# A change to a kernel

A Trainium2 kernel in Tile. Each change is traced through the code before it is run; then its result is given, and at the end why.

## The inputs

From the reference program:

~~~python
D_MODEL = 1024
BATCH = 1
SEQ = 512
DEPTH = 1
N_HEADS_A = 8
HEAD_DIM = 64
N_KV_GROUPS = 2
Q_PER_GROUP = N_HEADS_A // N_KV_GROUPS
D_ATTN = N_HEADS_A * HEAD_DIM
D_KV = N_KV_GROUPS * HEAD_DIM
CMP_BLOCK = 32
CMP_STRIDE = 16
CMP_HIDDEN = 256
SLC_BLOCK = 64
N_SELECT = 16
N_LOCAL = 2
WINDOW = 512
Q_CHUNK = 128
ATTN_SCALE = HEAD_DIM ** -0.5
NEG = -1e30
FORCE_SCORE = 1e4
D_RNN = D_MODEL
N_RNN_BLOCKS = 16
RNN_BLOCK = D_RNN // N_RNN_BLOCKS
CONV_WIDTH = 4
LRU_C = 8.0
D_FF = 4 * D_MODEL
EPS = 1e-6
IN_SIZES = (D_ATTN, D_KV, D_KV, D_KV, D_KV, D_KV, D_KV, N_HEADS_A * 3, D_RNN, D_RNN, D_MODEL, D_MODEL)
IN_SPLITS = tuple(int(v) for v in np.cumsum(IN_SIZES)[:-1])
D_IN = int(sum(IN_SIZES))
kernel_name = "hybrid_nsa_rglru_gated_block"
~~~

The reference program's inputs, by name, type and shape:

~~~text
x: float32 [1, 512, 1024]
norm1_w: float32 [1, 1024]
w_in: float32 [1, 1024, 5400]
cmp_pos_k: float32 [1, 32, 64]
cmp_pos_v: float32 [1, 32, 64]
cmp_k_w1: float32 [1, 2048, 256]
cmp_k_w2: float32 [1, 256, 64]
cmp_v_w1: float32 [1, 2048, 256]
cmp_v_w2: float32 [1, 256, 64]
conv_w: float32 [1, 4, 1024]
conv_b: float32 [1, 1024]
lru_w_a: float32 [1, 16, 64, 64]
lru_b_a: float32 [1, 1024]
lru_w_i: float32 [1, 16, 64, 64]
lru_b_i: float32 [1, 1024]
lru_lambda: float32 [1, 1024]
w_up_attn: float32 [1, 512, 1024]
w_up_rnn: float32 [1, 1024, 1024]
w_out: float32 [1, 1024, 1024]
norm2_w: float32 [1, 1024]
mlp_w1: float32 [1, 1024, 4096]
mlp_w2: float32 [1, 4096, 1024]
final_norm_w: float32 [1024]
~~~

## The kernel

This version passes the check below.

~~~python
from contextlib import ExitStack
import concourse.bass as bass
import concourse.tile as tile
from concourse import mybir
from concourse._compat import with_exitstack
F32 = mybir.dt.float32
F32R = mybir.dt.float32r
BF16 = mybir.dt.bfloat16
NW = 10
AF = mybir.ActivationFunctionType
OP = mybir.AluOpType
AX = mybir.AxisListType
P = 128
S = 512
D = 1024
KD = D // P
NH = 8
NG = 2
DH = 64
NT = S // P
NCB = 32
EPS = 1e-6
ASC = DH ** -0.5
NEG = -1e30
FT = 32
CDF = 1
NTMP = 13
NWARM = 10
DMA_AHEAD = 5
CONV_AHEAD = 2
AV_LAG = 2
PORD = (1, 5, 6, 2, 7, 4, 3)
PLAST = (1, 5, 6, 2, 7, 4, 3)
SDVE = (15, 103)
PW = (1, 5, 6, 2, 7, 4, 3)
UORD = (0, 4, 1, 5, 2, 6, 3, 7)
WLO = "dd" * 14
HSEQ = "0PP1PP2PP3P"
TD = 2
QL = 6
YPOOL = (0,)
ML = 6
KLP = "dp"
QLP = "dd"
HLO = "dd"
ELO = "dd" * 7
LLO = "dd" * 14
PARTS = 2
MID = "kvSTcccccccc"
HPT = "mm"
HQD = 4
KPD = 3
XLO = "pd"
XHI = "ad"
XA, XB = 4, 20
XSTEP = 2
XN = 3
SCT = "av"
CDEL = 0
CLO = "ppdd" * 4
GSTEP = (2,) * 16
VEC = {}
_o = 0
for _n, _w in (("n1", 8), ("n2", 8), ("cw", 32), ("cb", 8), ("ba", 8), ("bi", 8), ("lam", 8)):
    VEC[_n] = (_o, _o + _w)
    _o += _w
NVEC = _o
RORDER = [(0, 0)] + [x for c in range(1, 8) for x in ((0, c), (1, c - 1))] + [(1, 7)]
@with_exitstack
def kernel_body(ctx: ExitStack, tc: tile.TileContext, a, out: bass.AP):
    nc = tc.nc
    pe, act, dve, pool, sp = nc.tensor, nc.scalar, nc.vector, nc.gpsimd, nc.sync
    const = ctx.enter_context(tc.tile_pool(name="const", bufs=1))
    ring = ctx.enter_context(tc.tile_pool(name="ring", bufs=1))
    wpool = ctx.enter_context(tc.tile_pool(name="wpool", bufs=3))
    tmp = ctx.enter_context(tc.tile_pool(name="tmp", bufs=NTMP))
    small = ctx.enter_context(tc.tile_pool(name="small", bufs=4))
    psum = ctx.enter_context(tc.tile_pool(name="psum", bufs=2, space=bass.MemoryType.PSUM))
    ctx.enter_context(tc.manual_schedule(engines={nc.tensor.engine, nc.sync.engine}))
    def f(x):
        return x.bitcast(F32)
    RING = {"X": 16, "A": 8, "B": 8, "R": 16, "T": 8}
    def rt(tag, name, dt=F32):
        return ring.tile([P, S], dt, name=name, tag=tag, bufs=RING[tag])
    def tt(name, shape=None, dt=F32):
        return tmp.tile(shape or [P, S], dt, name=name, tag="tmp")
    def wt(name, dt=F32R):
        return wpool.tile([P, 1024], dt, name=name, tag="w", bufs=NW)
    def pt(tag, name, shape=None):
        return psum.tile(shape or [P, S], F32, name=name, tag=tag)
    def st(name, shape):
        return small.tile(shape, F32, name=name)
    warm = const.tile([P, S], BF16, name="warm")
    dve.memset(warm, 0.0)
    tiny = const.tile([P, 1], F32, name="tiny")
    dve.memset(tiny, 0.0)
    act.activation(tiny, tiny, AF.Exp)
    wps = pt("av", "warm_ps")
    for _ in range(NWARM):
        pe.matmul(wps, lhsT=warm[:, 0:P], rhs=warm, start=True, stop=True)
    vec = const.tile([P, NVEC], F32, name="vec")
    sp.dma_start(vec, a["vec"])
    def v(n, c, k=1):
        o = VEC[n][0] + c * k
        return vec[:, o:o + k]
    jobs = []
    def job(src, n=1024, lo="dd", hi="aa"):
        jobs.append((src, n, lo + hi))
    for t in range(4):
        job(None)
    job(a["wz"][0])
    job(a["wz"][1])
    VK = ((0, 3), (3, 6), (6, 8))
    for k0, k1 in VK:
        job(a["wv"][:, k0 * 280:k1 * 280], (k1 - k0) * 280)
    job(a["wz"][2])
    job(a["wz"][3])
    mid = {"g": [a["wz"][t] for t in range(20, 36)], "c": [a["cw1"][c] for c in range(8)]}
    for x in MID:
        if x in mid:
            job(mid[x].pop(0), lo=CLO[2 * (7 - len(mid["c"])):][:2] if x == "c" else "dd")
    for w in mid["g"]:
        job(w)
    tail = [a["wz"][4 + 2 * c + kind] for kind, c in RORDER] + [a["wua"][n] for n in range(4)]
    for n, w in enumerate(tail):
        if XA <= n < XB:
            job(w, lo=XLO, hi=XHI)
        else:
            job(w)
    for j in UORD:
        job(a["wur"][j])
    WHEAD = len(jobs)
    for n, p in enumerate(PW):
        for u in range(2):
            jobs.append((("w", p, u), 1024, WLO[4 * n + 2 * u:][:2] + "aa"))
    CH = [[2 * n, 2 * n + 1] for n in range(6)] + [[12, 13, 14, 15]]
    NC = len(CH)
    CH = dict(enumerate(CH), w=[100, 101, 102, 103])
    units = ["h0", "h1", "h2", "h3"]
    for n in range(NC - 1):
        prods = list(PORD)
        units += [(n, prods.pop(0), 0) if x == "P" else f"h{4 * n + 4 + int(x)}" for x in HSEQ]
    units += [f"h{b}" for b in range(FT - 4, FT)]
    units += [(NC - 1, p, u) for p in PLAST for u in range(2)]
    LHEAD = len(jobs) + len(units) - 14
    for n, x in enumerate(units):
        if isinstance(x, str):
            job(a["w1"][int(x[1:])], lo=HLO)
        elif x[0] < NC - 1:
            jobs.append((x, 1024, ELO[2 * PORD.index(x[1]):][:2] + "aa"))
        else:
            jobs.append((x, 1024, LLO[2 * (n - len(units) + 14):][:2] + "aa"))
    raws, convs = {}, {}
    nxt = {"dma": 0, "conv": 0, "use": 0}
    def dma_to(i):
        while nxt["dma"] <= min(i, len(jobs) - 1):
            n = nxt["dma"]
            src, w, _ = jobs[n]
            if isinstance(src, tuple):
                if src[0] == NC - 1 and PLAST.index(src[1]) == 2 and nxt["use"] <= LHEAD:
                    break
                if src[0] == "w" and PW.index(src[1]) == 2 and nxt["use"] <= WHEAD:
                    break
                p_dma(*src)
                nxt["dma"] += 1
                continue
            if n >= 4:
                hi = wt("whi")
                pool.dma_start(hi[:, :w], src)
                raws[n] = hi
                nxt["dma"] += 1
                continue
            r = wt("wraw", F32)
            raws[n] = r
            if n < 4:
                for h in range(2):
                    k = 2 * n + h
                    sp.dma_start(xT[k], a["xT"][k])
                    sp.dma_start(r[:, h * S:(h + 1) * S], a["wq"][k])
            nxt["dma"] += 1
    def split(hi, lo, src, eng="d", he="a"):
        if he == "a":
            act.copy(hi, src)
        else:
            dve.tensor_copy(hi, src)
        (pool if eng == "p" else dve).tensor_tensor(lo, src, f(hi), op=OP.subtract)
    def conv_to(i, parts=1):
        while nxt["conv"] <= min(i, len(jobs) - 1):
            n = nxt["conv"]
            src, w, eng = jobs[n]
            dma_to(n)
            if not isinstance(src, tuple):
                hi, lo = raws[n], wt("wlo")
                act.activation(lo[:, :w], f(hi[:, :w]), AF.Copy, scale=-1.0)
                pool.dma_start(lo[:, :w], src, accum_op=OP.add)
                convs[n] = (hi, lo)
            else:
                hi = wt("whi")
                lo = wt("wlo")
                q = -(-w // (2 * parts)) * 2
                for m in range(parts):
                    sl = slice(m * q, min(w, (m + 1) * q))
                    if isinstance(jobs[n][0], tuple):
                        fn = lambda hi=hi, lo=lo, sl=sl, n=n, eng=eng, m=m: p_conv(jobs[n][0], m, hi[:, sl], lo[:, sl], eng[m])
                    else:
                        fn = lambda hi=hi, lo=lo, sl=sl, n=n, eng=eng, m=m: split(hi[:, sl], lo[:, sl], raws[n][:, sl], eng[m % 2], eng[2 + m % 2])
                    if m == 0:
                        fn()
                    else:
                        defer(m, fn)
                convs[n] = (hi, lo)
            nxt["conv"] += 1
    RPOS = {0: [(0, 0)], 1: [(0, 1)], 2: [(1, 1)], 3: [(1, 0)]}
    RW = {0: [(0, 0)], 1: [(0, 1)], 2: [(1, 1), (1, 0)]}
    if PW[1] == 2:
        RW = {0: [(0, 0)], 1: [(1, 0)], 2: [(0, 1), (1, 1)]}
    RLAST = {0: [(0, 0)], 1: [(0, 1)], 2: [(1, 1), (1, 0)]}
    BUSE = {1: (0, 0), 5: (0, 0), 6: (0, 0), 7: (0, 1), 2: (1, 0), 4: (0, 0), 3: (1, 1)}
    PREP = {5: ((0, 0), (0, 1), (0, 0)), 6: ((0, 0), (1, 1), (0, 0)), 7: ((0, 1), (1, 1), (0, 1)),
            4: ((0, 0), (1, 0), (0, 0))}
    AFTER = {1: (5,), 5: (6, 7), 6: (4,)}
    braw = {}
    def p_dma(n, prod, u):
        last = n == NC - 1
        pos = (PW if n == "w" else PLAST if last else PORD).index(prod)
        prs = CH[n][2 * u:2 * u + 2]
        if n == "w":
            if pos == 2 and u == 0:
                for x, y in RW[2][::-1] if RW[2][0] == (1, 1) else RW[2]:
                    for pr in CH[n]:
                        braw[pr, x, y] = rt("R", f"braw{pr}_{x}{y}")
            for x, y in RW.get(pos, ()):
                if pos < 2:
                    r = wt("wraw", F32)
                for m, pr in enumerate(prs):
                    if pos < 2:
                        braw[pr, x, y] = r[:, m * S:(m + 1) * S]
                    sp.dma_start(braw[pr, x, y], a["wo"][pr - 100, x, y])
            return
        for x, y in (RLAST if last else RPOS).get(pos, ()):
            for pr in prs:
                r = rt("R" if last and x else "B", f"braw{pr}_{x}{y}")
                sp.dma_start(r, a["w2"][pr * 2 + x, y])
                braw[pr, x, y] = r
    def p_conv(key, m, hi, lo, eng):
        n, prod, u = key
        pr = CH[n][2 * u + m]
        split(hi, lo, braw[(pr,) + BUSE[prod]], eng)
        for nx in AFTER.get(prod, ()):
            o, i0, i1 = (braw[(pr,) + k] for k in PREP[nx])
            pool.tensor_tensor(o, i0, i1, op=OP.subtract)
    def wnext():
        i = nxt["use"]
        nxt["use"] += 1
        conv_to(i)
        dma_to(i + DMA_AHEAD)
        conv_to(i + CONV_AHEAD, PARTS)
        return convs.pop(i) if i in convs else raws[i]
    lanes = []
    deferred = []
    step = [3]
    slot = [0]
    def defer(n, fn):
        deferred.append((slot[0] + n, fn))
    def tick():
        slot[0] += 1
        due = [x for x in deferred if x[0] <= slot[0]]
        deferred[:] = [x for x in deferred if x[0] > slot[0]]
        for _, fn in due:
            fn()
        for ln in list(lanes):
            if next(ln, "end") == "end":
                lanes.remove(ln)
    def drain():
        while lanes or deferred:
            tick()
    xT = [rt("T", f"xT{k}") for k in range(KD)]
    dma_to(3)
    ones = const.tile([P, P], F32, name="ones")
    dve.memset(ones, 1.0)
    ident = const.tile([P, P], F32, name="ident")
    pool.affine_select(ident, ones, pattern=[[-1, P]], compare_op=OP.is_equal, fill=0.0,
                       base=0, channel_multiplier=1)
    mhalf = const.tile([P, NT], F32, name="mhalf")
    dve.memset(mhalf, -0.5)
    def ss_mm(sqs, nt, name):
        ps = pt("av", name + "_ss", [P, nt])
        n = len(sqs)
        for m, sq in enumerate(sqs):
            for i in range(nt):
                pe.matmul(ps[:, i:i + 1], lhsT=sq[:, i * P:(i + 1) * P], rhs=ones[:, 0:1],
                          start=(m == 0 and i == 0), stop=(m == n - 1), skip_group_check=True)
        return ps
    def ss_pow(ps, nt, power, name, r=None):
        ms = st(name + "_ms", [P, nt])
        dve.tensor_scalar(ms, ps, 1.0 / D, EPS, op0=OP.mult, op1=OP.add)
        if r is None:
            r = st(name + "_r", [P, nt])
        if power == -1:
            dve.reciprocal(r, ms)
        else:
            pool.tensor_tensor(r, ms, mhalf[:, :nt], op=OP.pow)
        return r
    def ss_bcast(r, nt, name):
        pb = pt("av", name + "_b", [P, nt * P])
        for i in range(nt):
            pe.matmul(pb[:, i * P:(i + 1) * P], lhsT=r[:, i:i + 1].to_broadcast([P, P]), rhs=ident,
                      start=(i == 0), stop=True, skip_group_check=True)
        return pb
    sqa = tt("sqa")
    qps = [pt("mm", "q0"), pt("mm", "q1"), pt("s", "q2"), pt("s", "q3")]
    rb = const.tile([P, S], F32, name="rb")
    xwh, xwl, wq = [], [], []
    for k in range(KD):
        if k % 2 == 0:
            raw = raws[k // 2]
            wh2 = wt("whi")
            wl2 = wt("wlo")
            nxt["use"] += 1
            nxt["conv"] += 1
        hs = slice((k % 2) * S, (k % 2 + 1) * S)
        xh = rt("R", f"xwh{k}", F32R)
        xl = rt("R", f"xwl{k}", F32R)
        act.copy(wh2[:, hs], raw[:, hs])
        act.activation(xh, xT[k], AF.Identity, scale=v("n1", k))
        dve.tensor_tensor(wl2[:, hs], raw[:, hs], f(wh2[:, hs]), op=OP.subtract)
        dve.scalar_tensor_tensor(xl, xT[k], v("n1", k), f(xh), op0=OP.mult, op1=OP.subtract)
        if k == 0:
            pool.tensor_tensor(sqa, xT[k], xT[k], op=OP.mult)
        else:
            sq = tt("sq")
            act.activation(sq, xT[k], AF.Square)
            pool.tensor_tensor(sqa, sqa, sq, op=OP.add)
        xwh.append(xh)
        xwl.append(xl)
        wq.append((wh2[:, hs], wl2[:, hs]))
    rc = const.tile([P, NT], F32, name="rc")
    rch = const.tile([P, NT], F32, name="rch")
    for k in range(KD):
        for t in range(3):
            for j in range(4):
                cs = slice(j * P, (j + 1) * P)
                l_, r_ = ((wq[k][0], xwh[k]), (wq[k][1], xwh[k]), (wq[k][0], xwl[k]))[t]
                pe.matmul(qps[j], lhsT=l_[:, cs], rhs=r_, start=(k == 0 and t == 0),
                          stop=(k == KD - 1 and t == 2))
        if k == 5:
            ss = ss_mm([sqa], NT, "n1")
            rs_ = ss_pow(ss, NT, -0.5, "n1", rc)
            dve.tensor_scalar(rch, rc, 0.5, None, op0=OP.mult)
        if k == 6:
            rb_ps = ss_bcast(rs_, NT, "n1")
            act.copy(rb, rb_ps)
    dma_to(4 + 3)
    conv_to(5)
    xnh, xnl = [], []
    for k in range(KD):
        xnh.append(rt("X", f"xnh{k}", F32R))
        xnl.append(rt("X", f"xnl{k}", F32R))
    def xn_lane():
        for k in range(KD):
            x32 = tt("x32")
            dve.scalar_tensor_tensor(x32, xT[k], v("n1", k), rb, op0=OP.mult, op1=OP.mult)
            act.copy(xnh[k], x32)
            pool.tensor_tensor(xnl[k], x32, f(xnh[k]), op=OP.subtract)
            yield
    qs = [rt("A", f"qs{h}", F32R) for h in range(NH)]
    def q_evac(j):
        q32 = tt("q32")
        dve.tensor_tensor(q32, qps[j], rb, op=OP.mult)
        e, o = qs[2 * j], qs[2 * j + 1]
        act.copy(e[0:64], q32[0:64])
        act.copy(o[64:128], q32[64:128])
        (pool if QLP[0] == "p" else dve).tensor_tensor(e[64:128], q32[0:64], f(e[0:64]), op=OP.subtract)
        (pool if QLP[1] == "p" else dve).tensor_tensor(o[0:64], q32[64:128], f(o[64:128]), op=OP.subtract)
    def unit_mm(ps, w, ah, al, ks, first=True, last=True, sl=slice(0, S), o=0, ticks=True):
        wh, wl = w
        n = len(ks)
        for i, k in enumerate(ks):
            c = slice(o + i * P, o + (i + 1) * P)
            pe.matmul(ps, lhsT=wh[:, c], rhs=ah[k][:, sl], start=(first and i == 0), stop=False)
            pe.matmul(ps, lhsT=wl[:, c], rhs=ah[k][:, sl], start=False, stop=False)
            pe.matmul(ps, lhsT=wh[:, c], rhs=al[k][:, sl], start=False, stop=(last and i == n - 1))
            if ticks and i % step[0] == step[0] - 1 and i < n - 1:
                tick()
    def full_unit(ah, al, name, evac, tag="mm"):
        w = wnext()
        ps = pt(tag, name)
        unit_mm(ps, w, ah, al, range(KD))
        evac(ps)
        tick()
    def z_unit(name, evac, tag="mm"):
        full_unit(xnh, xnl, name, evac, tag)
    def xw_unit(name, evac, tag):
        full_unit(xwh, xwl, name, evac, tag)
    o1 = tt("o1", [P, NT, NCB])
    pool.memset(o1, 1.0)
    m01 = const.tile([P, NT, NCB], F32, name="m01")
    pool.affine_select(m01, o1, pattern=[[P, NT], [-16, NCB]], compare_op=OP.is_ge, fill=0.0,
                       base=-31, channel_multiplier=1)
    mneg = const.tile([P, NT, NCB], F32, name="mneg")
    tri = const.tile([P, P], BF16, name="tri")
    pool.affine_select(tri, warm[:, 0:P], pattern=[[-1, P]], compare_op=OP.is_ge, fill=NEG,
                       base=0, channel_multiplier=1)
    identb = const.tile([P, P], BF16, name="identb")
    uc = const.tile([P, 8], F32, name="uc")
    ac = const.tile([P, 8], F32, name="ac")
    hb = const.tile([P, 16], F32, name="hb")
    def constants():
        dve.tensor_scalar(mneg, m01, 1e30, -1e30, op0=OP.mult, op1=OP.add)
        dve.tensor_copy(identb, ident)
        o = VEC["ba"][0]
        dve.tensor_scalar(hb, vec[:, o:o + 16], 0.5, None, op0=OP.mult)
        lam = vec[:, VEC["lam"][0]:VEC["lam"][1]]
        ez, sv, s2, ser = (st(n, [P, 8]) for n in ("ez", "sv", "s2", "ser"))
        dve.scalar_tensor_tensor(ez, lam, -1.0, lam, op0=OP.mult, op1=OP.max)
        act.activation(ez, ez, AF.Exp, scale=-1.0)
        yield
        dve.tensor_scalar(sv, ez, 2.0, None, op0=OP.add)
        dve.reciprocal(sv, sv)
        dve.tensor_tensor(sv, ez, sv, op=OP.mult)
        dve.tensor_tensor(s2, sv, sv, op=OP.mult)
        yield
        dve.tensor_scalar(ser, s2, 1.0 / 17, None, op0=OP.mult)
        for n in (15, 13, 11, 9, 7, 5, 3):
            dve.scalar_tensor_tensor(ser, ser, 1.0 / n, s2, op0=OP.add, op1=OP.mult)
            if n in (13, 9):
                yield
        dve.scalar_tensor_tensor(ser, ser, 1.0, sv, op0=OP.add, op1=OP.mult)
        yield
        dve.tensor_scalar(s2, lam, -1.0, 0.0, op0=OP.mult, op1=OP.max)
        dve.scalar_tensor_tensor(ser, ser, 2.0, s2, op0=OP.mult, op1=OP.add)
        dve.tensor_scalar(uc, ser, 2.0, None, op0=OP.mult)
        dve.tensor_scalar(ac, ser, -4.0, None, op0=OP.mult)
    kh, kl = {}, {}
    def k_evac(ps, br):
        k32 = tt("k32")
        dve.tensor_tensor(k32, ps, rb, op=OP.mult)
        for g in range(NG):
            rs, ro = slice(g * 64, g * 64 + 64), slice(64 - g * 64, 128 - g * 64)
            h = rt("B", f"kh{br}{g}", F32R)
            l = rt("B", f"kl{br}{g}", F32R)
            act.copy(h[rs], k32[rs])
            act.copy(h[ro], k32[rs])
            (pool if KLP[0] == "p" else dve).tensor_tensor(l[rs], k32[rs], f(h[rs]), op=OP.subtract)
            if KLP[1] == "a":
                act.copy(l[ro], f(l[rs]))
            else:
                (pool if KLP[1] == "p" else dve).tensor_tensor(l[ro], k32[rs], f(h[rs]), op=OP.subtract)
            kh[br, g], kl[br, g] = h, l
    def q_lane():
        for j in range(4):
            q_evac(j)
            yield
    lanes.append(q_lane())
    xw_unit("k0", lambda ps: k_evac(ps, 0), "t")
    xw_unit("k1", lambda ps: k_evac(ps, 1), "t")
    lanes.append(xn_lane())
    vs = [const.tile([P, 2, NG, P], F32R, name=f"vs{i}", tag="vs", bufs=NT) for i in range(NT)]
    gt = const.tile([P, NT, 24], F32, name="gt")
    vps = [pt("mm", "v0"), pt("mm", "v1"), pt("s", "v2"), pt("s", "v3")]
    for k0, k1 in VK:
        wh, wl = wnext()
        for k in range(k0, k1):
            ws = slice((k - k0) * 280, (k - k0 + 1) * 280)
            for i in range(NT):
                isl = slice(i * P, (i + 1) * P)
                o_ = vps[i][:, :280]
                pe.matmul(o_, lhsT=xwh[k][:, isl], rhs=wh[:, ws], start=(k == 0), stop=False)
                pe.matmul(o_, lhsT=xwh[k][:, isl], rhs=wl[:, ws], start=False, stop=False)
                pe.matmul(o_, lhsT=xwl[k][:, isl], rhs=wh[:, ws], start=False, stop=(k == KD - 1))
        tick()
    for i in (2, 3, 0, 1):
        pv = vps[i][:, 0:256].rearrange("p (b g d) -> p b g d", b=2, g=NG)
        act.activation(vs[i][:, :, :, 0:64], pv, AF.Copy, scale=rc[:, i:i + 1])
        act.activation(gt[:, i, :], vps[i][:, 256:280], AF.Tanh, scale=rch[:, i:i + 1])
        for b in range(2):
            dve.scalar_tensor_tensor(vs[i][:, b, :, 64:128], pv[:, b], rc[:, i:i + 1], f(vs[i][:, b, :, 0:64]),
                                     op0=OP.mult, op1=OP.subtract)
        dve.tensor_scalar(gt[:, i, :], gt[:, i, :], 0.5, 0.5, op0=OP.mult, op1=OP.add)
    lanes.append(constants())
    cw2k = const.tile([P, 2, P], F32, name="cw2k")
    sp.dma_start(cw2k, a["cw2k"])
    cw2v = const.tile([P, 2, DH], F32, name="cw2v")
    sp.dma_start(cw2v, a["cw2v"])
    kcd = const.tile([P, NG, 2, NCB], F32R, name="kcd")
    vcs = const.tile([2 * NCB, NG, P], F32R, name="vcs")
    ready = {}
    def gelu_t(x, t):
        act.activation(t, x, AF.Square)
        dve.tensor_scalar(t, t, 0.044715, 1.0, op0=OP.mult, op1=OP.add)
        dve.tensor_tensor(t, t, x, op=OP.mult)
        act.activation(t, t, AF.Tanh, scale=0.7978845608028654)
    def big(name, shape, dt=F32):
        return const.tile(shape, dt, name=name, tag="big", bufs=2)
    T = [big(f"T{w}", [P, 16, NG, NCB]) for w in range(2)]
    posr = const.tile([P, 2, 16], F32, name="posr")
    sp.dma_start(posr, a["pos"])
    sel = const.tile([P, DH], F32, name="sel")
    pool.tensor_tensor(sel, ident[:, 0:DH], ident[:, DH:P], op=OP.add)
    for w in range(2):
        for g in range(NG):
            pool.tensor_copy(T[w][:, :, g, NCB - 1], posr[:, w, :])
    tc_ = {}
    def t_evac(ps, w):
        for g in range(NG):
            rs = slice(g * 64, g * 64 + 64)
            for hf in range(2):
                sl = slice(hf, hf + 1)
                pv = ps[rs].rearrange("p (n s) -> p n s", s=16)
                rv = rb[rs].rearrange("p (n s) -> p n s", s=16)
                for m in range(2):
                    o_ = T[w][hf * 64:hf * 64 + 64, m * 8:m * 8 + 8, g, 0:NCB - 1].rearrange("p j n -> p n j")
                    dve.tensor_tensor(o_, pv[:, m:m + NCB - 1, hf::2], rv[:, m:m + NCB - 1, hf::2], op=OP.mult)
        for c in range(4):
            t = ring.tile([P, 4, 2, DH], F32R, name=f"tc{c}", tag="T", bufs=8)
            src = T[w][:, c * 4:c * 4 + 4].rearrange("p j g n -> p j (g n)")
            act.copy(t[:, :, 0], src)
            dve.tensor_tensor(t[:, :, 1], src, f(t[:, :, 0]), op=OP.subtract)
            tc_[w, c] = t
    def cmp_finish(hp, w):
        hs = tt("hs", [P, 2 * P])
        act.copy(hs, hp)
        for _ in range(HQD):
            yield
        hq = pt("t", "hq", [P, 2, NG, NCB])
        for hf in range(2):
            pe.matmul(hq[:, hf].rearrange("p g n -> p (g n)"), lhsT=hs[:, hf * P:hf * P + P], rhs=sel,
                      start=(hf == 0), stop=True, skip_group_check=True)
        hx = tt("hx", [P, 2, NG, NCB])
        t1 = tt("ht1", [P, 2, NG, NCB])
        act.copy(t1, hq)
        for hf in range(2):
            dve.tensor_scalar(hx[:, hf], t1[:, hf], t1[:, hf, 0, NCB - 1:NCB], None, op0=OP.add)
        yield
        act.activation(t1, hx, AF.Square)
        dve.tensor_scalar(t1, t1, 0.044715, 1.0, op0=OP.mult, op1=OP.add)
        dve.tensor_tensor(t1, t1, hx, op=OP.mult)
        yield
        act.activation(t1, t1, AF.Tanh, scale=0.7978845608028654)
        dve.tensor_scalar(t1, t1, 0.5, 0.5, op0=OP.mult, op1=OP.add)
        dve.tensor_tensor(hx, hx, t1, op=OP.mult)
        for _ in range(KPD):
            yield
        if w == 0:
            kp = pt("t", "kp", [P, NG * NCB])
            for hf in range(2):
                pe.matmul(kp, lhsT=cw2k[:, hf, :], rhs=hx[:, hf].rearrange("p g n -> p (g n)"),
                          start=(hf == 0), stop=(hf == 1))
            kpv = kp.rearrange("p (g n) -> p g n", g=NG)
            act.copy(kcd[:, :, 0], kpv)
            dve.tensor_tensor(kcd[:, :, 1], kpv, f(kcd[:, :, 0]), op=OP.subtract)
        else:
            vp = pt("t", "vp", [NCB, NG, DH])
            for g in range(NG):
                for hf in range(2):
                    pe.matmul(vp[:, g, :], lhsT=hx[:, hf, g, :], rhs=cw2v[:, hf, :],
                              start=(g == 0 and hf == 0), stop=(hf == 1), skip_group_check=True)
            for m in range(2):
                rs = slice(m * NCB, (m + 1) * NCB)
                act.copy(vcs[rs, :, 0:64], vp)
                dve.tensor_tensor(vcs[rs, :, 64:128], vp, f(vcs[0:NCB, :, 0:64]), op=OP.subtract)
        yield
        ready["c", w] = True
    def cmp_units():
        for w in range(2):
            hp = pt(HPT, f"hid{w}", [P, 2 * P])
            for c in range(4):
                ws = wnext()
                for jj in range(4):
                    for m in range(2):
                        pe.matmul(hp, lhsT=tc_[w, c][:, jj].rearrange("p l n -> p (l n)"),
                                  rhs=ws[m][:, jj * 256:jj * 256 + 256],
                                  start=(c == 0 and jj == 0 and m == 0), stop=(c == 3 and jj == 3 and m == 1))
                if c == 3:
                    lanes.append(cmp_finish(hp, w))
                yield
    ath = [rt("T", f"ath{k}", F32R) for k in range(4)]
    atl = [rt("T", f"atl{k}", F32R) for k in range(4)]
    def av_evac(av, g, i):
        up = tt("up", [64, S])
        act.copy(up, av[64:128])
        a32 = tt("a32", [P, 2, P])
        avv = av[0:64].rearrange("p (j e t) -> p j e t", j=2, e=2)
        upv = up.rearrange("p (j e t) -> p j e t", j=2, e=2)
        for e in range(2):
            dve.tensor_tensor(a32[e * 64:(e + 1) * 64], avv[:, :, e, :], upv[:, :, e, :], op=OP.add)
        def fin():
            for j in range(2):
                c = g * 2 + j
                cs = slice(i * P, (i + 1) * P)
                act.copy(ath[c][:, cs], a32[:, j, :])
                dve.tensor_tensor(atl[c][:, cs], a32[:, j, :], f(ath[c][:, cs]), op=OP.subtract)
        defer(1, fin)
    pcs = {}
    def cmp_probs(i):
        while ("c", 0) not in ready:
            yield
        for _ in range(CDEL):
            yield
        sc = pt(SCT, "sc", [P, NH, 2, NCB])
        for h in range(NH):
            g = h // 4
            pe.matmul(sc[:, h], lhsT=qs[h][:, i * P:(i + 1) * P], rhs=kcd[:, g],
                      start=(h == 0), stop=True, skip_group_check=True)
        pc = small.tile([P, NH, NCB], F32, name="pc", bufs=1)
        dve.scalar_tensor_tensor(pc, sc[:, :, 1], ASC, mneg[:, i, None, :].to_broadcast([P, NH, NCB]),
                                 op0=OP.mult, op1=OP.add)
        dve.scalar_tensor_tensor(pc, sc[:, :, 0], ASC, pc, op0=OP.mult, op1=OP.add)
        mx = st("cmx", [P, NH])
        dve.tensor_reduce(mx, pc, op=OP.max, axis=AX.X)
        dve.tensor_tensor(pc, pc, mx[:, :, None].to_broadcast([P, NH, NCB]), op=OP.subtract)
        yield
        act.activation(pc, pc, AF.Exp)
        yield
        dve.tensor_tensor(pc, pc, m01[:, i, None, :].to_broadcast([P, NH, NCB]), op=OP.mult)
        sm = st("csm", [P, NH])
        dve.tensor_reduce(sm, pc, op=OP.add, axis=AX.X)
        dve.tensor_scalar(sm, sm, 1e-20, None, op0=OP.max)
        dve.reciprocal(sm, sm)
        dve.tensor_tensor(sm, sm, gt[:, i, 0:24:3], op=OP.mult)
        dve.tensor_tensor(pc, pc, sm[:, :, None].to_broadcast([P, NH, NCB]), op=OP.mult)
        yield
        pcs[i] = pc
    items = [(i, g, br) for i in range(NT) for g in range(NG) for br in range(2)]
    probs = {}
    def s_lane():
        for n, (i, g, br) in enumerate(items):
            nk = (i + 1) * P
            hpb = min(4, S // nk)
            while n - len([x for x in ready if x[0] == "tr"]) > 1:
                yield
            mx = st("mx", [P, 4])
            nb = st("nb", [P, 4])
            sm = st("sm", [P, 4])
            heads = []
            per = S // nk if i < 2 else 1
            if i >= 2 and n % 2:
                store = [big("pr", [P, 2, 512]) for _ in range(2)]
                heads = [store[r // 2][:, r % 2, 0:nk] for r in range(4)]
            else:
                store = [tt("pr", [P, per, nk]) for _ in range(4 // per)]
                heads = [store[r // per][:, r % per, :] for r in range(4)]
            for h0 in range(0, 4, hpb):
                sb = pt("s", "sb", [P, hpb, nk])
                for r in range(hpb):
                    h = g * 4 + h0 + r
                    q_ = qs[h][:, i * P:(i + 1) * P]
                    pe.matmul(sb[:, r, :], lhsT=q_, rhs=kh[br, g][:, 0:nk], start=(r == 0), stop=False,
                              skip_group_check=True)
                    pe.matmul(sb[:, r, :], lhsT=q_, rhs=kl[br, g][:, 0:nk], start=False, stop=False,
                              skip_group_check=True)
                pe.matmul(sb[:, :, i * P:nk], lhsT=identb, rhs=tri[:, None, :].to_broadcast([P, hpb, P]),
                          start=False, stop=True, skip_group_check=True)
                hsl = slice(h0, h0 + hpb)
                dve.tensor_reduce(mx[:, hsl], sb, op=OP.max, axis=AX.X)
                dve.tensor_scalar(nb[:, hsl], mx[:, hsl], -ASC, None, op0=OP.mult)
                def exps(h0=h0, sb=sb, heads=heads, nb=nb, sm=sm, hpb=hpb):
                    for r in range(hpb):
                        c = slice(h0 + r, h0 + r + 1)
                        act.activation(heads[h0 + r], sb[:, r, :], AF.Exp, bias=nb[:, c], scale=ASC,
                                       accum_out=sm[:, c])
                defer(1, exps)
                last = h0 + hpb == 4
                if last:
                    def fin(n=n, i=i, g=g, br=br, sm=sm, heads=heads):
                        rr = st("rr", [P, 4])
                        dve.tensor_scalar(rr, sm, 1e-20, None, op0=OP.max)
                        dve.reciprocal(rr, rr)
                        dve.tensor_tensor(rr, rr, gt[:, i, g * 12 + br + 1:g * 12 + br + 11:3], op=OP.mult)
                        for r in range(4):
                            dve.tensor_scalar(heads[r], heads[r], rr[:, r:r + 1], None, op0=OP.mult)
                        probs[n] = heads
                    defer(2, fin)
                yield
        ready["s", 0] = True
    def tr_step(src, rows, w_, av, first, last, fin=None):
        tp = pt("t", "tp", [rows, 4, P])
        for r in range(4):
            pe.transpose(tp[:, r, :], src(r), ident)
        tpv = tp.rearrange("p r t -> p (r t)")
        if rows == P:
            th = tt("th", [rows, S], F32R)
            tl = tt("tl", [rows, S], F32R)
            split(th, tl, tpv)
            parts = (th, tl)
        else:
            th = tt("th", [2 * rows, S], F32R)
            act.copy(th[0:rows], tpv)
            dve.tensor_tensor(th[rows:2 * rows], tpv, f(th[0:rows]), op=OP.subtract)
            parts = (th,)
        def mm():
            for m, t in enumerate(parts):
                pe.matmul(av, lhsT=w_, rhs=t, start=(first and m == 0), stop=(last and m == len(parts) - 1))
            if fin:
                fin()
        defer(AV_LAG, mm)
    def tr_lane():
        for n, (i, g, br) in enumerate(items):
            while n not in probs:
                yield
            for _ in range(1 if n else TD):
                yield
            if br == 0:
                av = pt("av", "av")
            if g == 0 and br == 0:
                lanes.append(cmp_probs(i))
            heads = probs.pop(n)
            for kb in range(i + 1):
                tr_step(lambda r: heads[r][:, kb * P:(kb + 1) * P], P, vs[kb][:, br, g, :], av,
                        br == 0 and kb == 0, False)
                if kb == i:
                    ready["tr", n] = True
                yield
            if br == 1:
                while i not in pcs or ("c", 1) not in ready:
                    yield
                tr_step(lambda r: pcs[i][:, g * 4 + r, :], NCB, vcs[:, g, :], av, False, True,
                        lambda av=av, g=g, i=i: av_evac(av, g, i))
                yield
    tga, tgb = [], []
    def gate_evac(n, ps):
        t = rt("R", f"tg{n}")
        act.activation(t, ps, AF.Tanh, scale=0.5)
        (tga if n < 8 else tgb).append(t)
    cmp = cmp_units()
    ng = 0
    for x in MID + "g" * (16 - MID.count("g")):
        if x == "c":
            next(cmp)
            tick()
        elif x == "T":
            lanes.append(tr_lane())
        elif x == "S":
            lanes.append(s_lane())
        elif x == "k":
            xw_unit("kc", lambda ps: t_evac(ps, 0), "av")
        elif x == "v":
            xw_unit("vc", lambda ps: t_evac(ps, 1), "av")
        else:
            step[0] = GSTEP[ng]
            z_unit(f"g{ng}", lambda ps, n=ng: gate_evac(n, ps))
            ng += 1
    while ("s", 0) not in ready:
        tick()
    step[0] = XSTEP
    xc, gg = {}, {}
    def xr_evac(c, ps):
        x = rt("A", f"xc{c}")
        act.activation(x, ps, AF.Identity, scale=v("cw", c * 4 + 3), bias=v("cb", c))
        for sft in (1, 2, 3):
            dve.scalar_tensor_tensor(x[:, sft:], ps[:, :S - sft], v("cw", c * 4 + 3 - sft), x[:, sft:],
                                     op0=OP.mult, op1=OP.add)
        xc[c] = x
    def gr_evac(c, ps):
        x = rt("B", f"gr{c}")
        act.copy(x, ps)
        t = tt("gt1")
        act.activation(t, x, AF.Square)
        dve.tensor_scalar(t, t, 0.044715, 1.0, op0=OP.mult, op1=OP.add)
        def g1():
            dve.tensor_tensor(t, t, x, op=OP.mult)
            act.activation(t, t, AF.Tanh, scale=0.7978845608028654)
        def g2():
            dve.scalar_tensor_tensor(x, t, 1.0, x, op0=OP.add, op1=OP.mult)
            gg[c] = x
        defer(1, g1)
        defer(2, g2)
    lru = {}
    def lru_lane():
        while ("tr", len(items) - 1) not in ready:
            yield
        for c in range(KD):
            if c % 4 == 0:
                h = big("lwh", [P, 1024], F32R)
                l = big("lwl", [P, 1024], F32R)
                for q in range(2):
                    qsl = slice(q * 512, q * 512 + 512)
                    raw = tt("lwraw", [P, 512])
                    sp.dma_start(raw, a["lw"][c // 4][:, qsl])
                    split(h[:, qsl], l[:, qsl], raw)
                    yield
            while c not in xc:
                yield
            xh = tt("xch", dt=F32R)
            xl = tt("xcl", dt=F32R)
            split(xh, xl, xc[c])
            for _ in range(4):
                yield
            tr = tt("lt")
            if c < 4:
                ti = tt("lti")
            else:
                ti = const.tile([P, S], F32, name=f"lti{c}", tag="vs", bufs=NT)
            for w, t in ((0, tr), (1, ti)):
                cs = slice(((c % 4) * 2 + w) * P, ((c % 4) * 2 + w + 1) * P)
                ps = pt("s", f"lg{w}")
                pe.matmul(ps, lhsT=h[:, cs], rhs=xh, start=True, stop=False)
                pe.matmul(ps, lhsT=l[:, cs], rhs=xh, start=False, stop=False)
                pe.matmul(ps, lhsT=h[:, cs], rhs=xl, start=False, stop=True)
                act.activation(t, ps, AF.Tanh, scale=0.5, bias=hb[:, w * 8 + c:w * 8 + c + 1])
            def p1(c=c, tr=tr, ti=ti):
                dve.scalar_tensor_tensor(xc[c], ti, 1.0, xc[c], op0=OP.add, op1=OP.mult)
                act.activation(ti, tr, AF.Exp, scale=ac[:, c:c + 1], bias=ac[:, c:c + 1])
                act.activation(tr, tr, AF.Tanh, scale=uc[:, c:c + 1], bias=uc[:, c:c + 1])
            def p2(c=c, tr=tr, ti=ti):
                dve.tensor_scalar(tr, tr, 1e-30, None, op0=OP.max)
                dve.scalar_tensor_tensor(xc[c], ti, 1.0, xc[c], op0=OP.add, op1=OP.mult)
                lru[c] = (ti, tr)
            defer(1, p1)
            defer(2, p2)
            yield
            if c % 4 == 3:
                while c not in lru or c not in gg:
                    yield
                lanes.append(scan_lane(range(c - 3, c + 1)))
    rn = {}
    rnh, rnl = [None] * 8, [None] * 8
    def rn_split(c):
        rnh[c] = rt("X", f"rnh{c}", F32R)
        rnl[c] = rt("X", f"rnl{c}", F32R)
        act.activation(rnh[c], rn[c], AF.Copy, scale=0.25)
        dve.scalar_tensor_tensor(rnl[c], rn[c], 0.25, f(rnh[c]), op0=OP.mult, op1=OP.subtract)
    def scan_lane(cs):
        for c in cs:
            act.activation(lru[c][1], lru[c][1], AF.Sqrt)
        act.activation(tiny, tiny, AF.Tanh)
        yield
        for c in cs:
            aa, u = lru[c]
            dve.tensor_tensor(u, u, xc[c], op=OP.mult)
            dve.tensor_tensor_scan(aa, aa, u, 0.0, op0=OP.mult, op1=OP.add)
            dve.tensor_tensor(aa, aa, gg[c], op=OP.mult)
            rn[c] = aa
            if c >= 4:
                rn_split(c)
            yield
    lanes.append(lru_lane())
    for n, (kind, c) in enumerate(RORDER):
        if n == XN:
            step[0] = 3
        if kind:
            z_unit(f"gr{c}", lambda ps: gr_evac(c, ps))
        else:
            z_unit(f"xr{c}", lambda ps: xr_evac(c, ps))
    def rn_lane():
        for c in range(4):
            rn_split(c)
            yield
    lanes.append(rn_lane())
    for n in range(4):
        w = wnext()
        for jj in range(2):
            j = n * 2 + jj
            ps = pt(("mm", "t")[j % 2], f"ua{j}")
            unit_mm(ps, w, ath, atl, range(4), o=jj * 512)
            dve.scalar_tensor_tensor(tga[j], tga[j], 1.0, ps, op0=OP.add, op1=OP.mult)
            tick()
    drain()
    hp_, hf32 = {}, {}
    def combos(p, x, h, tags=("X", "X", "A")):
        e, q = hp_, hf32
        if x == 0:
            t = const.tile([P, S], F32R, name=f"ha{p}", tag="vs", bufs=NT)
            split(t[:, 0:256], t[:, 256:512], h[:, 0:256])
            sb = tt("sb")
            pool.tensor_tensor(sb[:, 0:256], h[:, 0:256], h[:, 256:512], op=OP.subtract)
            q[p] = (h, sb)
            e[p, 1] = (t[:, 0:256], t[:, 256:512])
            return
        h0, sb = q.pop(p)
        hh, hl = rt(tags[0], f"hh{p}", F32R), rt(tags[0], f"hl{p}", F32R)
        split(hh, hl, h)
        e[p, 2] = (hh[:, 0:256], hl[:, 0:256])
        e[p, 4] = (hh[:, 256:512], hl[:, 256:512])
        sa = tt("sa")
        en = dve if p in SDVE else pool
        en.tensor_tensor(sa[:, 0:256], h0[:, 256:512], h[:, 256:512], op=OP.add)
        en.tensor_tensor(sa[:, 256:512], sa[:, 0:256], h0[:, 0:256], op=OP.subtract)
        en.tensor_tensor(sb[:, 256:512], h[:, 0:256], sa[:, 256:512], op=OP.subtract)
        def fin():
            for t, tag, pr in ((sa, tags[1], (5, 6)), (sb, tags[2], (7, 3))):
                sh, sl = rt(tag, f"sh{p}", F32R), rt(tag, f"sl{p}", F32R)
                split(sh, sl, t)
                for m in range(2):
                    ms = slice(m * 256, (m + 1) * 256)
                    e[p, pr[m]] = (sh[:, ms], sl[:, ms])
        if CDF:
            defer(CDF, fin)
        else:
            fin()
    def ur_evac(j, ps):
        dve.scalar_tensor_tensor(tgb[j], tgb[j], 1.0, ps, op0=OP.add, op1=OP.mult)
        dve.tensor_tensor(tga[j], tga[j], tgb[j], op=OP.add)
        combos(100 + j % 4, j // 4, tga[j], ("A", "B", "X"))
    for j in UORD:
        full_unit(rnh, rnl, f"ur{j}", lambda ps: ur_evac(j, ps))
    x2 = [[None] * 2 for _ in range(NT)]
    for i in range(NT):
        for c in range(2):
            x2[i][c] = rt("T", f"x2_{i}{c}")
    for c in range(2):
        for i in range(NT):
            sp.dma_start(x2[i][c], a["xt"][i, c])
    fwb = [big(f"fwb{c}", [P, S]) for c in range(2)]
    for c in range(2):
        sp.dma_start(fwb[c], a["fw"][c:c + 1, :].to_broadcast([P, S]))
    ssq = const.tile([P, NT, 2], F32, name="ssq")
    r2 = const.tile([P, NT], F32, name="r2")
    hnh = [rt("R", f"hnh{j}", F32R) for j in range(KD)]
    hnl = [rt("R", f"hnl{j}", F32R) for j in range(KD)]
    def sumsq(i, c):
        junk = tt("junk")
        act.activation(junk, x2[i][c], AF.Square, accum_out=ssq[:, i, c:c + 1])
    def hn_lane(c, tags):
        for jj in range(4):
            j = c * 4 + jj
            tp = pt(tags[jj % len(tags)], f"xt{j}")
            for i in range(NT):
                pe.transpose(tp[:, i * P:(i + 1) * P], x2[i][c][:, jj * P:(jj + 1) * P], ident)
            act.activation(hnh[j], tp, AF.Identity, scale=v("n2", j))
            dve.scalar_tensor_tensor(hnl[j], tp, v("n2", j), f(hnh[j]), op0=OP.mult, op1=OP.subtract)
            yield
    def norm2():
        ms = st("n2_ms", [P, NT])
        dve.tensor_tensor(ms, ssq[:, :, 0], ssq[:, :, 1], op=OP.add)
        dve.tensor_scalar(ms, ms, 1.0 / D, EPS, op0=OP.mult, op1=OP.add)
        dve.reciprocal(r2, ms)
    bank = {}
    PTAG = {1: "s", 6: "s", 7: "s", 5: "t", 3: "t", 2: "av", 4: "av"}
    ADDS = {1: ((0, 0),), 6: ((0, 1),), 7: ((1, 0), (1, 1)), 5: ((1, 1),), 3: ((0, 1),), 2: ((0, 0),), 4: ((1, 0),)}
    LASTADD = {n: {y: p for p in o for y in ADDS[p]} for n, o in (("w", PW), (NC - 1, PLAST))}
    def p_mm(n, prod, u, q, w):
        wh, wl = w
        fresh = u == 0 and prod in (1, 5, 2, 4)
        end = 2 * u + 2 == len(CH[n])
        if fresh:
            bank[PTAG[prod], q] = pt(PTAG[prod], f"p{n}_{prod}{q}")
        ps = bank[PTAG[prod], q]
        for m in range(2):
            ah, al = hp_[CH[n][2 * u + m], prod]
            qs_ = slice(q * P, (q + 1) * P)
            ws = slice(m * S, (m + 1) * S)
            pe.matmul(ps, lhsT=ah[:, qs_], rhs=wh[:, ws], start=(fresh and m == 0), stop=False,
                      skip_group_check=True)
            pe.matmul(ps, lhsT=ah[:, qs_], rhs=wl[:, ws], start=False, stop=False, skip_group_check=True)
            pe.matmul(ps, lhsT=al[:, qs_], rhs=wh[:, ws], start=False, stop=(end and m == 1),
                      skip_group_check=True)
        if end:
            for t, c in ADDS[prod]:
                acc(n, 2 * t + q, c, ps, n in LASTADD and LASTADD[n][t, c] == prod)
        tick()
    def p_unit(n, prod, u):
        w = wnext()
        for q in range(2):
            p_mm(n, prod, u, q, w)
    def p_last(n, prod):
        ws = [wnext(), wnext()]
        for q in range(2):
            for u in range(2):
                p_mm(n, prod, u, q, ws[u])
    def h_evac(b, ps):
        h = tt("h32")
        act.activation(h, ps, AF.Relu)
        dve.tensor_tensor(h, h, h, op=OP.mult)
        combos(b // 2, b % 2, h)
    def h_unit(b):
        full_unit(hnh, hnl, f"h{b}", lambda ps: h_evac(b, ps))
    fins, pend = {}, []
    def flush():
        while pend:
            pend.pop(0)()
    def acc(n, i, c, ps, sq):
        dve.scalar_tensor_tensor(x2[i][c], ps, 0.5 if n == "w" else r2[:, i:i + 1], x2[i][c],
                                 op0=OP.mult, op1=OP.add)
        if n == NC - 1:
            flush()
        if not sq:
            return
        sumsq(i, c)
        if n == "w":
            return
        if i not in fins:
            m0 = st("n3_m0", [P, 1])
            dve.tensor_scalar(m0, ssq[:, i, c:c + 1], 1.0 / D, EPS, op0=OP.mult, op1=OP.add)
            xf = rt("R", f"xf{i}")
            pool.tensor_tensor(xf, x2[i][c], fwb[c], op=OP.mult)
            fins[i] = (c, m0, xf)
            return
        c0, m0, xf = fins[i]
        ms, rs = st("n3_ms", [P, 1]), st("n3_rs", [P, 1])
        dve.scalar_tensor_tensor(ms, ssq[:, i, c:c + 1], 1.0 / D, m0, op0=OP.mult, op1=OP.add)
        pool.tensor_tensor(rs, ms, mhalf[:, 0:1], op=OP.pow)
        def fin():
            y0, y1 = rt("R", f"y{i}0"), rt("R", f"y{i}1")
            if i in YPOOL:
                pool.tensor_tensor(y0, xf, rs.to_broadcast([P, S]), op=OP.mult)
            else:
                act.activation(y0, xf, AF.Copy, scale=rs)
            dve.scalar_tensor_tensor(y1, x2[i][c], rs, fwb[c], op0=OP.mult, op1=OP.mult)
            for cc, y in ((c, y1), (c0, y0)) if i in YPOOL else ((c0, y0), (c, y1)):
                sp.dma_start(out[i, cc], y)
        pend.append(fin)
    for n, p in enumerate(PW):
        if n == 6:
            lanes.append(hn_lane(0, ("mm",)))
        for u in range(2):
            p_unit("w", p, u)
    w01 = [wnext(), wnext()]
    h01 = [pt("mm", f"h{b}") for b in range(2)]
    hl_ = hn_lane(1, ("s", "av"))
    for b in range(2):
        unit_mm(h01[b], w01[b], hnh, hnl, range(4), last=False)
        tick()
    for _ in hl_:
        pass
    norm2()
    for b in range(2):
        unit_mm(h01[b], w01[b], hnh, hnl, range(4, 8), first=False, o=4 * P)
        h_evac(b, h01[b])
        tick()
    for x in units[2:]:
        if isinstance(x, str):
            h_unit(int(x[1:]))
        elif x[0] < NC - 1 or x[1] not in PLAST[QL:]:
            p_unit(*x)
        elif x[2] == 0:
            if x[1] == PLAST[ML]:
                ctx.enter_context(tc.manual_schedule(engines={pe.engine, sp.engine, act.engine, dve.engine, pool.engine}))
            p_last(*x[:2])
    flush()
    drain()
def kernel(**inputs):
    import numpy as np
    import concourse.bacc as _bacc
    import concourse.tile as _tile
    from concourse import mybir as _mybir
    from concourse.bass_utils import run_bass_kernel_spmd as _run
    g = {n: np.asarray(x) for n, x in inputs.items()}
    def cols(x):
        return x.reshape(-1, P).T
    def tiles(w):
        k, m = w.shape
        return np.ascontiguousarray(
            w.reshape(k // P, P, m // P, P).transpose(2, 1, 0, 3).reshape(m // P, P, k))
    w_in = g["w_in"][0]
    off = np.cumsum([0, 512, 128, 128, 128, 128, 128, 128, 24, 1024, 1024, 1024, 1024])
    sec = [w_in[:, off[i]:off[i + 1]] for i in range(12)]
    arr = {}
    arr["xT"] = g["x"][0].T.reshape(KD, P, S)
    arr["vec"] = np.concatenate(
        [cols(g["norm1_w"][0]), cols(g["norm2_w"][0]),
         g["conv_w"][0].reshape(4, KD, P).transpose(2, 1, 0).reshape(P, 32),
         cols(g["conv_b"][0]), cols(g["lru_b_a"][0]), cols(g["lru_b_i"][0]), cols(g["lru_lambda"][0])], axis=1)
    arr["wq"] = sec[0].reshape(KD, P, 512)
    xr, gr = tiles(sec[8]), tiles(sec[9])
    arr["wz"] = np.concatenate(
        [tiles(sec[3]), tiles(sec[5]), tiles(sec[1]), tiles(sec[2]),
         np.stack([xr, gr], axis=1).reshape(16, P, D), tiles(sec[10]), tiles(sec[11])], axis=0)
    wv = np.concatenate([sec[4], sec[6], sec[7]], axis=1)
    arr["wv"] = wv.reshape(KD, P, 280).transpose(1, 0, 2).reshape(P, KD * 280)
    cw1 = []
    for n in ("cmp_k_w1", "cmp_v_w1"):
        cw1.append(g[n][0].reshape(4, 4, P, 256).transpose(0, 2, 1, 3).reshape(4, P, 1024))
    arr["cw1"] = np.concatenate(cw1, axis=0)
    w2k = g["cmp_k_w2"][0].reshape(2, P, DH).transpose(1, 0, 2)
    arr["cw2k"] = np.concatenate([w2k, w2k], axis=2)
    arr["cw2v"] = g["cmp_v_w2"][0].reshape(2, P, DH).transpose(1, 0, 2)
    pos = [g[n][0].reshape(16, 2, DH).transpose(1, 2, 0).reshape(P, 1, 16) for n in ("cmp_pos_k", "cmp_pos_v")]
    arr["pos"] = np.concatenate(pos, axis=1)
    lw = np.zeros((KD, P, 2, P), np.float32)
    for w, n in enumerate(("lru_w_a", "lru_w_i")):
        b = g[n][0].reshape(KD, 2, DH, DH)
        for h in range(2):
            lw[:, h * DH:(h + 1) * DH, w, h * DH:(h + 1) * DH] = b[:, h]
    arr["lw"] = lw.reshape(2, 4, P, 256).transpose(0, 2, 1, 3).reshape(2, P, 1024)
    ua = tiles(g["w_up_attn"][0])
    arr["wua"] = ua.reshape(4, 2, P, 512).transpose(0, 2, 1, 3).reshape(4, P, 1024)
    arr["wur"] = tiles(g["w_up_rnn"][0])
    arr["wo"] = g["w_out"][0].reshape(2, 4, P, 2, S).transpose(1, 0, 3, 2, 4)
    arr["w1"] = tiles(g["mlp_w1"][0])
    arr["w2"] = g["mlp_w2"][0].reshape(FT, P, 2, S).transpose(0, 2, 1, 3)
    arr["xt"] = g["x"][0].reshape(NT, P, 2, S).transpose(0, 2, 1, 3)
    arr["fw"] = g["final_norm_w"].reshape(2, S)
    nc = _bacc.Bacc("TRN2", target_bir_lowering=False, num_devices=1)
    arrays, aps = {}, {}
    for n, x in arr.items():
        x = np.ascontiguousarray(x)
        arrays[f"in_{n}_dram"] = x
        aps[n] = nc.dram_tensor(f"in_{n}_dram", x.shape, _mybir.dt.from_np(x.dtype), kind="ExternalInput").ap()
    o = nc.dram_tensor("out_0_dram", (NT, 2, P, S), F32, kind="ExternalOutput").ap()
    with _tile.TileContext(nc) as tc:
        kernel_body(tc, aps, o)
    r = _run(nc, [arrays], core_ids=[0])
    y = np.asarray(r.results[0]["out_0_dram"])
    return np.ascontiguousarray(y.transpose(0, 2, 1, 3).reshape(1, S, D))
~~~

## The check

Each version is built for the chip and then run in the instruction-level simulator with its race detector on. The run must end, and the outputs must be finite and agree with the reference within bounds. A version can fail by a data race, a semaphore race, a deadlock, NaN or inf, wrong values, a read of memory that it has not written, or a refusal by the build. The simulator fills memory that was never written with NaN and refuses most reads of bytes that still belong to an earlier tile. Tile gives a tile its slot at its first write; tiles of one tag take their slots in the order in which the code first writes them, while other ready work may be reordered; a deadlock over slots is found when the kernel is built. The race detector takes semaphore waits and drains, with what follows from them, as order. Queue order serves between TensorE's matmuls and transposes, except in the row-tile case below; on another engine it does not order a compute instruction's write after an earlier compute instruction's read, whatever the distance. It also counts as data races, when nothing orders them, two engines on one PSUM bank and 32-partition quadrant, reads included; two matmuls from different row tiles of one tiling mode into one bank and quadrant; and two Pool instructions in which different Q7 cores both read or both write the same 16 partitions, the cores being counted from each operand's start partition. A wait on an engine's compute instruction covers its earlier compute instructions. Most reads of SBUF or PSUM bytes last written under another tensor's name are refused, padding included.

## Change 1, to the kernel above

~~~diff
--- before.py
+++ after.py
@@ -76,7 +76,7 @@
     tmp = ctx.enter_context(tc.tile_pool(name="tmp", bufs=NTMP))
     small = ctx.enter_context(tc.tile_pool(name="small", bufs=4))
     psum = ctx.enter_context(tc.tile_pool(name="psum", bufs=2, space=bass.MemoryType.PSUM))
-    ctx.enter_context(tc.manual_schedule(engines={nc.tensor.engine, nc.sync.engine}))
+    ctx.enter_context(tc.manual_schedule(engines={pe.engine, sp.engine, act.engine, dve.engine, pool.engine}))
     def f(x):
         return x.bitcast(F32)
     RING = {"X": 16, "A": 8, "B": 8, "R": 16, "T": 8}
@@ -891,7 +891,7 @@
     def ur_evac(j, ps):
         dve.scalar_tensor_tensor(tgb[j], tgb[j], 1.0, ps, op0=OP.add, op1=OP.mult)
         dve.tensor_tensor(tga[j], tga[j], tgb[j], op=OP.add)
-        combos(100 + j % 4, j // 4, tga[j], ("A", "B", "X"))
+        combos(100 + j % 4, j // 4, tga[j], ("A", "B", "R"))
     for j in UORD:
         full_unit(rnh, rnl, f"ur{j}", lambda ps: ur_evac(j, ps))
     x2 = [[None] * 2 for _ in range(NT)]
~~~

### Trace

1. The hunks.
 - Hunk 1 extends `manual_schedule` from PE and SP to all five engines for the whole body. It touches every slot wait, but no shape.
 - Hunk 2 moves `sh{p}`/`sl{p}` of `sb` for p=100..103 (products 7 and 3) from tag X to tag R: eight tiles of the same [P,S] F32R. Bufs stay 16 for both tags.

2. Names and nesting. `pe, act, dve, pool, sp` are bound above the changed line. The later `enter_context(tc.manual_schedule(...))` at `PLAST[ML]` already nested inside a PE/SP one, so an overlapping nest is exercised by the passing code.

3. Criterion. With every queue in code order, a slot wait is harmless if, at each first write, the earlier tiles needing later code accesses leave a free slot. Otherwise ACT, DVE or Pool can sit in front of the instruction that frees it. The tags named below are counted this way.

4. Would X have stuck? `rnh`/`rnl` fill 16 X slots until the last `ur` unit's matmuls. Pair 100's `fin` runs in the tick after j=4. An X write there would hold ACT while `ur1` evacuation waits behind it on DVE. Tag R removes that wait, if R has room.

5. R during `UORD = (0,4,1,5,2,6,3,7)`. Sixteen `tg` tiles are live. After j=0 and j=4, tgb0, tgb4, tga0 and tga4 have had their last access, since `combos` reads `h` and `h0` before `fin`. Twelve remain and `fin` adds 2: 14. The second pair gives 8+4=12, the third 4+6=10, and the last gives 0+8=8. Slots come from a free pool, so freed slots need not be the oldest.

6. R in the w phase. `dma_to` breaks on pos 2 while `nxt["use"] <= WHEAD`, so eight `braw` tiles come at `wnext` of W0: 8+8=16. The new tiles live to product 3 (W12, W13). Does `hn_lane(0)` at `n == 6` find room? (1,0) ends with product 2's conversion and PREP 4. (1,1) ends with product 3's conversions, started at W10 and W11, with deferred halves ticked there. All eight `braw` are gone. Four ticks write four hnh/hnl pairs: 8+8=16, exactly full. `hn_lane(1)` starts after W13's matmuls, when the new eight are dead: 16 again.

7. Later R. Last-phase `braw` waits for `use > LHEAD`, after h31 has read hnh/hnl. Eight `braw` plus four `xf`, with `y` coming as `braw` dies, stays within 16.

8. Tag w, NW=10.
 - Start: four raws, with hi/lo pairs added as raws die; peak 3+6=9 or less.
 - Steady: six `hi` and three `lo`, 9.
 - U7: conversions U7, W0, W1 take 6, raws W0..W3 take 4: 10. W0 to W8 also stay at 10.
 - `w01`: h0..h4 hi plus four lo, 9. `p_last`: two pairs, 4.

9. Tag T. `xn_lane` gets three ticks in the V loop and two in `kc`, leaving three xT live when `t_evac(ps, 0)` writes four: 7. Two more in `vc`, plus the tick between, clear xT before the other four. `ath`/`atl` wait for `("c", 1)`, after every `tc` matmul; x2 follows the `ua` units.

10. Tags A, B, X, vs, big. `xc` and `gr` follow `("s", 0)`, when the s-lane is over and the last `cmp_probs` matmuls are emitted. X rn tiles for c>=4 need `gg[7]`, after the final z unit; the others come from `rn_lane`. B in the h phase: next (0,0) loads at position 7, while product 4 at position 8 was converted from position 6. X holds four pairs times 4 =16, A 4 times 2 =8, vs four `ha`. `big` probabilities for n=11 wait until n=9's transposes are emitted, by the `> 1` gate.

11. tmp, 13. Attention late: `pr` 4, th/tl 4 with `AV_LAG` 2, up/a32 2, one `gt1`: 11. LRU c=3: tr/ti 8, xch/xcl 2, gt1 1: 11. The c=4 raw piece comes as xch/xcl are dead. Scan then frees tr tiles.

12. PSUM. PE order is unchanged. `exps` is deferred one tick and runs before the next `sb` of tag s, and q evacuation finishes inside the k0/k1 ticks before `v0`. `hn_lane(0)` evacuates each mm tile in its own step before h01. `pc` with bufs=1 is rewritten only after the previous i's last transpose.

13. Data. `e[p,7]` and `e[p,3]` still point to the tiles just written by `split`, under their own names, and ACT/DVE writes to SBUF are legal. Tile orders slot reuse by semaphores, so fixed order adds no unordered pair. Values are unchanged.

14. Weighing. No fault is found. The riskiest new access is the hnh/hnl write into a full R ring during product 3, closed by the conversion of W12/W13 two units earlier. A miscounted slot would be a build-time deadlock. The forecast is a pass.

Verdict before the run: it passes the check (chance of passing: 80 in 100).

### Result

The version passed the check.

## Why change 1 passed

A near version deadlocked:

~~~text
DeadlockException: Deadlock detected!
Tile sh100_3790 (needed by I-3792, InstTensorCopy from kernel.py::183) is waiting for a slot of tag 'X' of pool 'ring' (bufs=16); all of that tag's slots are held by rnh0_3538, rnh1_3549, rnh2_3565, rnh3_3573, rnh4_3600, rnh5_3611, rnh6_3628, rnh7_3639, rnl0_3539, rnl1_3550, rnl2_3566, rnl3_3574, rnl4_3601, rnl5_3612, rnl6_3629, rnl7_3640.
Tile ur2_3886 (needed by I-3887, InstMatmult from kernel.py::380) is waiting for a slot of tag 'mm' of pool 'psum' (bufs=2); all of that tag's slots are held by ur1_3799, ur5_3837.
If the tiles on a line above must be live at the same time, raise bufs= for their tag or give some of them another tag.
[cut]
~~~

From that version to this one:

~~~diff
--- before.py
+++ after.py
@@ -892,5 +892,5 @@
         dve.scalar_tensor_tensor(tgb[j], tgb[j], 1.0, ps, op0=OP.add, op1=OP.mult)
         dve.tensor_tensor(tga[j], tga[j], tgb[j], op=OP.add)
-        combos(100 + j % 4, j // 4, tga[j], ("A", "B", "X"))
+        combos(100 + j % 4, j // 4, tga[j], ("A", "B", "R"))
     for j in UORD:
         full_unit(rnh, rnl, f"ur{j}", lambda ps: ur_evac(j, ps))
~~~

The easiest place to break was the output-projection preparation between `ur4` and `ur1`. After `ur4`, the deferred `fin` in `combos` writes `sh100`. The near version puts it under tag X, where `rnh0..7` and `rnl0..7` hold all 16 slots. Those are operands of every remaining `ur` matmul.

The message shows the cycle: `sh100` waits for X, and `ur2` waits for an `mm` slot held by `ur1` and `ur5`. Since every engine is in code order, the `act.copy` into `sh100` stops ACT. The subtract that reads it most likely stops DVE, ahead of the `scalar_tensor_tensor` that evacuates `ur1`.

`("A", "B", "R")` removes that wait. Sixteen `tg` tiles fill R. By the first `fin`, `tga0`, `tga4`, `tgb0` and `tgb4` have had their last access, leaving 12, and two new tiles make 14. Eight survive with eight `braw` tiles, exactly 16. All `braw` conversions are written before `hn_lane(0)` adds eight.

The kernel before the change used tag X safely because ACT, DVE and Pool were not in manual order there, so other ready work could pass the wait. The rule comes from the task's statement of Tile and the message: under a fixed order, a slot must not depend on work queued behind its first write.

On a chip. No chip run of this version is shown, and a pass in the simulator leaves that open.

The trace in hindsight. The forecast was right. Steps 4 to 6 decided it: X would have stuck, and R has room through the `braw` and `hnh` writes.

Step 8 is false in these two places. "peak 3+6=9": with six converted tiles two raws remain, 8; the peak is 1+8=9 at k=6. "W0 to W8 also stay at 10": the first (0,1) raw dies with W8's conversion and the second with W9's, so W7 needs 9 and W8 needs 8. Neither passes `NW = 10`.

Step 11's tmp counts cover chosen moments and leave out the `sa`/`sb` phase. The pass settles the doubt about a miscounted slot for this build. The near version's message confirms step 4.

To carry over. When ACT, DVE and Pool are put under manual order, check each deferred first write for a full tag whose holders are still read by later matmuls, and count the tag it moves to through its last reader.
